# A change to a kernel

A Trainium2 kernel in Tile. Each change is traced through the code before it is run; then its result is given, and at the end why.

## The inputs

From the reference program:

~~~python
D_MODEL = 1024
BATCH = 1
SEQ = 512
DEPTH = 2
GRID_W = 64
CTX_LEN = 256
D_MIX = D_MODEL
CONV_W = D_MIX // 4
CONV_GROUPS = 4
CONV_K = 31
GLA_W = D_MIX // 4
GLA_HEADS = 4
GLA_DV = GLA_W // GLA_HEADS
GLA_DK = GLA_DV // 2
GLA_RANK = 16
GLA_GATE_NORM = 16.0
GLA_CHUNK = 64
ATT_W = D_MIX - CONV_W - GLA_W
HEAD_DIM = 64
N_HEADS = ATT_W // HEAD_DIM
N_KV_HEADS = 2
Q_BLOCK = 128
ROPE_BASE = 10000.0
ROT_FREQS = HEAD_DIM // 4
D_FF = 2816
N_MOD = 9
EPS = 1e-6
IN_SIZES = (CONV_W, CONV_W, GLA_HEADS * GLA_DK, GLA_HEADS * GLA_DK, GLA_W, GLA_W,
            GLA_RANK, GLA_RANK, ATT_W, N_KV_HEADS * HEAD_DIM, N_KV_HEADS * HEAD_DIM)
IN_WIDTH = sum(IN_SIZES)
kernel_name = "hymba_style_conv_gla_gqa_macaron_dit"
_drawn_inputs = setup_inputs
def setup_inputs(seed: int = 0) -> dict:
    key = jax.random.key(seed)
    ks = jax.random.split(key, 20)
    nrm = lambda k, shape, s: jax.random.normal(k, shape, jnp.float32) * s
    D = D_MODEL
    return {
        "x": nrm(ks[0], (BATCH, SEQ, D), 1.0),
        "c": nrm(ks[1], (BATCH, D), 1.0),
        "ctx": nrm(ks[2], (BATCH, CTX_LEN, D), 1.0),
        "c_ctx": nrm(ks[3], (D,), 1.0),
        "w_ada": nrm(ks[4], (DEPTH, D, N_MOD * D), 0.5 * D ** -0.5),
        "b_ada": nrm(ks[5], (DEPTH, N_MOD * D), 0.02),
        "g_norm": 1.0 + nrm(ks[6], (DEPTH, 3, D), 0.02),
        "w_ffn_in": nrm(ks[7], (DEPTH, 2, D, 2 * D_FF), D ** -0.5),
        "w_ffn_out": nrm(ks[8], (DEPTH, 2, D_FF, D), D_FF ** -0.5),
        "w_in": nrm(ks[9], (DEPTH, D, IN_WIDTH), D ** -0.5),
        "w_out": nrm(ks[10], (DEPTH, D_MIX, D), D_MIX ** -0.5),
        "w_dw": nrm(ks[11], (DEPTH, CONV_K, CONV_W), CONV_K ** -0.5),
        "b_dw": nrm(ks[12], (DEPTH, CONV_W), 0.02),
        "conv_norm_g": 1.0 + nrm(ks[13], (DEPTH, CONV_W), 0.02),
        "conv_norm_b": nrm(ks[14], (DEPTH, CONV_W), 0.02),
        "w_gla_gate": nrm(ks[15], (DEPTH, 2, GLA_RANK, GLA_HEADS * GLA_DK), GLA_RANK ** -0.5),
        "b_gla_gate": nrm(ks[16], (DEPTH, 2, GLA_HEADS * GLA_DK), 0.1),
        "gla_norm_g": 1.0 + nrm(ks[17], (DEPTH, GLA_HEADS, GLA_DV), 0.02),
        "q_norm_g": 1.0 + nrm(ks[18], (DEPTH, HEAD_DIM), 0.02),
        "k_norm_g": 1.0 + nrm(ks[19], (DEPTH, HEAD_DIM), 0.02),
    }
def setup_inputs(seed=0):
    import zlib
    import numpy as np
    out = dict(_drawn_inputs(seed))
    spreads = {}
    factors = {'ctx': 2.811,
     'g_norm': 6.318,
     'b_dw': 43.465,
     'conv_norm_g': 64.0,
     'conv_norm_b': 64.0,
     'b_gla_gate': 8.0,
     'gla_norm_g': 8.0,
     'q_norm_g': 8.0,
     'k_norm_g': 8.0}
    for name, (base, spread) in spreads.items():
        noise = np.random.default_rng([zlib.crc32(name.encode()), seed]).standard_normal(out[name].shape)
        drawn = base * np.exp(spread * noise) if base else spread * noise
        out[name] = __import__('jax').numpy.asarray(drawn.astype(out[name].dtype))
    for name, factor in factors.items():
        out[name] = (out[name] * factor).astype(out[name].dtype)
    return out
~~~

## The kernel

This version passes the check below. Parts that the changes do not touch are left out, as marked.

~~~python
import itertools
from contextlib import ExitStack
import concourse.bass as bass
import concourse.tile as tile
from concourse import mybir
from concourse._compat import with_exitstack
F32 = mybir.dt.float32
F32R = mybir.dt.float32r
I32 = mybir.dt.int32
AF = mybir.ActivationFunctionType
ALU = mybir.AluOpType
AX = mybir.AxisListType
PSUM = bass.MemoryType.PSUM
P = 128
D = 1024
KT = D // P
NX = 512
NCT = 256
T = NX + NCT
DEPTH = 2
FT = 22
N_MOD = 9
CONV_K = 31
EPS = 1e-6
TOKW = 416
O_BADA = 0
O_GN = 72
O_WDW = O_GN + 24
O_BDW = O_WDW + 62
O_CNG = O_BDW + 2
O_CNB = O_CNG + 2
O_GLG = O_CNB + 2
O_QN = O_GLG + 2
O_KN = O_QN + 1
O_WG = O_KN + 1
CSTW = O_WG + 256
G_ID = 0
G_CEN = 128
G_UF = 256
G_UB = 384
G_SF = 512
G_SB = 640
G_COS = 768
G_SIN = 1280
G_HM = 1792
G_SEL = 1796
G_UM = 1798
G_ONE = 1926
GLBW = 1928
SEGX = (0, NX)
SEGC = (NX, NCT)
HW = T + 2
SLOTS = {"a": 4, "b": 4, "c": 2, "d": 6, "A": 8, "E": 5, "F": 4, "v": 1, "q": 2, "m": 2}
HOLD = 2
ORDER = ['k001k1coos2oo2r', 'k101ock0o2323soro']
PD = [1, 1, 1, 1, 1, 2, 2, 2]
POOL = 3
GN = [13, 16, 18, 19, 22, 24]
TAPS = 16
TP = 0
CP = 6
NS = [1, 4, 5]
HK = 2
HS = [3, 4, 5, 6]
FU = [0]
PU = 8
APS = 0
PA = [7, -1]
FK = 7
ONE = 2
LE = 0
OT = 0
FS = [2, 2]
FP = 1
FN = 2
FSTEP = 1
AM = 0
LA = 2
@with_exitstack
def backbone_kernel(ctx: ExitStack, tc: tile.TileContext, xT_d, cT_d, wada_d, w1_d, w2_d, wt_d, wk_d, wo_d,
                    cst_d, glb_d, out_d):
    nc = tc.nc
    const = ctx.enter_context(tc.tile_pool(name="const", bufs=1))
    wp = ctx.enter_context(tc.tile_pool(name="wp", bufs=1))
    sp = ctx.enter_context(tc.tile_pool(name="sp", bufs=1))
    sm = ctx.enter_context(tc.tile_pool(name="sm", bufs=4))
    big = ctx.enter_context(tc.tile_pool(name="big", bufs=2, space=PSUM))
    sml = ctx.enter_context(tc.tile_pool(name="sml", bufs=2, space=PSUM))
    park = ctx.enter_context(tc.tile_pool(name="park", bufs=1, space=bass.MemoryType.DRAM))
    glb = const.tile([P, GLBW], F32, name="glb")
    cst = [const.tile([P, CSTW], F32, name=f"cst{l}") for l in range(DEPTH)]
    mods = [const.tile([P, 2, N_MOD * KT], F32, name=f"mods{l}") for l in range(DEPTH)]
    gs = [const.tile([P, 2, 3 * KT], F32, name=f"gs{l}") for l in range(DEPTH)]
    sc = const.tile([P, KT, 2], F32, name="sc")
    one32 = const.tile([P, 32], F32, name="one32")
    ident = glb[:, G_ID:G_ID + P]
    ones = glb[:, G_ONE:G_ONE + 1]
    sel2 = glb[:, G_SEL:G_SEL + 2]
    uf = [glb[:, G_UF:G_UF + P], glb[:, G_UB:G_UB + P]]
    um = [glb[:, G_UM:G_UM + 64], glb[:, G_UM + 64:G_UM + P]]
    us = [glb[:, G_SF:G_SF + P], glb[:, G_SB:G_SB + P]]
    cen = glb[:, G_CEN:G_CEN + P]
    cos = glb[:, G_COS:G_COS + NX]
    sin = glb[:, G_SIN:G_SIN + NX]
    hm = glb[:, G_HM:G_HM + 4]
    def slot(tag, name, shape=(P, T), dt=F32):
        return sp.tile(list(shape), dt, tag=tag, name=name, bufs=SLOTS[tag[0]])
    def htiles(g, name, n=T):
        hh = [slot(("aaaacddd"[k]) + g, f"{name}h{k}", (P, n), F32R) for k in range(KT)]
        hl = [slot(("bbbbcddd"[k]) + g, f"{name}l{k}", (P, n), F32R) for k in range(KT)]
        return hh, hl
    def bigt(name):
        return big.tile([P, 1024], F32, tag="big", name=name)
    def smlt(name, shape=(P, 512), tag="sml"):
        return sml.tile(list(shape), F32, tag=tag, name=name, bufs=2 if tag == "sml" else 1)
    def load_split(src, n=1024):
        r = wp.tile([P, 1024], F32, tag="raw", name="raw", bufs=2)
        nc.sync.dma_start(out=r[:, :n], in_=src)
        hi = wp.tile([P, 1024], F32R, tag="whi", name="whi", bufs=3)
        lo = wp.tile([P, 1024], F32R, tag="wlo", name="wlo", bufs=3)
        nc.scalar.copy(out=hi[:, :n], in_=r[:, :n])
        nc.vector.tensor_tensor(out=lo[:, :n], in0=r[:, :n], in1=hi[:, :n].bitcast(F32), op=ALU.subtract)
        return hi, lo
    def split(hi, lo, src):
        nc.scalar.copy(out=hi, in_=src)
        nc.vector.tensor_tensor(out=lo, in0=src, in1=hi.bitcast(F32), op=ALU.subtract)
    def rsqrt(v, n, room=None):
        y = sm.tile([P, 12], F32, tag="rsq_y", name="rsq_y")[:, :n]
        if room is None:
            nv = sm.tile([P, 12], F32, tag="rsq_n", name="rsq_n")[:, :n]
            a = sm.tile([P, 12], F32, tag="rsq_a", name="rsq_a")[:, :n]
        else:
            nv, a = room[:, :n], room[:, 16:16 + n]
        nc.vector.tensor_scalar(out=a.bitcast(I32), in0=v.bitcast(I32), scalar1=1, scalar2=None,
                                op0=ALU.logical_shift_right)
        nc.vector.tensor_scalar(out=nv, in0=v, scalar1=-0.5, scalar2=None, op0=ALU.mult)
        nc.vector.tensor_scalar(out=y.bitcast(I32), in0=a.bitcast(I32), scalar1=-1.0,
                                scalar2=float(0x5F3759DF), op0=ALU.mult, op1=ALU.add)
        for _ in range(3):
            nc.vector.tensor_tensor(out=a, in0=nv, in1=y, op=ALU.mult)
            nc.vector.tensor_tensor(out=a, in0=a, in1=y, op=ALU.mult)
            nc.vector.scalar_tensor_tensor(out=y, in0=a, scalar=1.5, in1=y, op0=ALU.add, op1=ALU.mult)
        return y
    def ada_out(l, m, nv, ps, nr, r0):
        sb = slot("F", "adasb", (P, 512))
        nc.scalar.copy(out=sb[:nr], in_=ps[:nr])
        yield
        pt = smlt("adapt", (P, 4, P))
        for s in range(4):
            nc.tensor.transpose(out=pt[:, s, :nr], in_=sb[:nr, s * P:(s + 1) * P], identity=ident[:nr, :nr])
        for v in range(nv):
# ... lines 152 to 164 left out
    def ada(l, m, tags):
        nv = 1 if l == DEPTH - 1 and m >= 5 else 2
        ps = None
        accs = []
        for half in range(2):
            acc = [slot("qm"[v], "adacc", (P, 512)) for v in range(nv)]
            for k in range(KT):
                r = slot(tags, "adaw", (P, 512))
                nc.sync.dma_start(out=r, in_=wada_d[l, m, k, :, half * 512:(half + 1) * 512])
                for v in range(nv):
                    t = acc[v] if k == 0 else slot("F", "adat", (P, 512))
                    nc.scalar.activation(out=t, in_=r, func=AF.Copy, scale=sc[:, k, v:v + 1])
                    if k:
                        nc.vector.tensor_tensor(out=acc[v], in0=acc[v], in1=t, op=ALU.add)
                if k < KT - 1:
                    yield
            accs.append(acc)
            yield
        ps = smlt("adaps", tag="ao")
        for half in range(2):
            for v in range(nv):
                j = nv * half + v
                nc.tensor.matmul(out=ps[32 * j:32 * j + 32, :], lhsT=one32, rhs=accs[half][v], start=True, stop=True)
        for _ in ada_out(l, m, nv, ps, 64 * nv, lambda v: (32 * v, 32 * nv)):
            pass
        yield
    def ada_first(l):
        cT = slot("c2", "cT", (P, KT, 2))
        nc.sync.dma_start(out=cT, in_=cT_d)
        nc.sync.dma_start(out=cst[l], in_=cst_d[l])
        nc.sync.dma_start(out=glb[:, :P], in_=glb_d[:, :P])
        nc.sync.dma_start(out=glb[:, G_ONE:], in_=glb_d[:, G_ONE:])
        spad = slot("c2", "spad", (P, KT, 32))
        nc.vector.memset(spad, 0.0)
        nc.scalar.activation(out=sc, in_=cT, func=AF.Silu)
        nc.vector.tensor_copy(out=spad[:, :, 0:2], in_=sc)
        ps = [smlt("adaps", tag=g) for g in ("ao", "pj")]
        tags = itertools.cycle(["a2"] * 4 + ["b2"] * 4 + ["d2"] * 6 + ["E"] * 5 + ["a1"] * 0)
        for m in (1, 0):
            for k in range(KT):
                for half in range(2):
                    r = slot(next(tags), "adaw", (P, 512))
                    nc.sync.dma_start(out=r, in_=wada_d[l, m, k, :, half * 512:(half + 1) * 512])
                    nc.tensor.matmul(out=ps[m][32 * half:32 * half + 32, :], lhsT=spad[:, k, :], rhs=r,
                                     start=(k == 0), stop=(k == KT - 1))
                if m == 0:
                    yield
            yield from ada_out(l, m, 2, ps[m], 64, lambda v: (v, 32))
            yield
    def chain(*gens):
        for g in gens:
            yield from g
    def advance(gen, n=1):
        for _ in range(n):
            if next(gen, StopIteration) is StopIteration:
                return
    xt = [None] * KT
    class Stats:
        def __init__(self):
            self.acc = slot("v", "acc")
            self.last = {}
        def square(self, seg, k):
            t0, n = seg
            if k == 0:
                nc.scalar.activation(out=self.acc[:, t0:t0 + n], in_=xt[k][:, t0:t0 + n], func=AF.Square)
                return
            s = slot("F", "sq")
            nc.scalar.activation(out=s[:, :n], in_=xt[k][:, t0:t0 + n], func=AF.Square)
            if k < KT - 1 or ONE >> self.wide & 1:
                eng = nc.gpsimd if POOL >> (t0 == 0) & 1 and (k < KT - 1 or LE) else nc.vector
                eng.tensor_tensor(out=self.acc[:, t0:t0 + n], in0=self.acc[:, t0:t0 + n], in1=s[:, :n], op=ALU.add)
            else:
                self.last[t0] = s
        def sums(self, seg):
            t0, n = seg
            s = self.last.get(t0)
            nt = n // P
            srcs = [self.acc[:, t0:t0 + n]] + ([] if s is None else [s[:, :n]])
            if self.wide:
                st = bigt("st")
                rb = st[:, 512:1024]
            else:
                st, rb = smlt("st"), None
            for i, src in enumerate(srcs):
                for t in range(nt):
                    nc.tensor.matmul(out=st[:, t:t + 1], lhsT=src[:, t * P:(t + 1) * P], rhs=ones,
                                     start=(i == 0 and t == 0), stop=(i == len(srcs) - 1 and t == nt - 1), skip_group_check=True)
            if self.wide:
                var = st[:, 16:16 + nt]
            else:
                var = sm.tile([P, 4], F32, tag="var", name="var")[:, :nt]
            nc.vector.tensor_scalar(out=var, in0=st[:, :nt], scalar1=1.0 / D, scalar2=EPS,
                                    op0=ALU.mult, op1=ALU.add)
            return rsqrt(var, nt, st[:, 32:64] if self.wide else None), rb
        def spread(self, seg, sums=None):
            r, rb = self.sums(seg) if sums is None else sums
            nt = seg[1] // P
            rb = smlt("rb") if rb is None else rb
            for t in range(nt):
                nc.tensor.transpose(out=rb[:, t * P:(t + 1) * P], in_=r[:, t:t + 1].to_broadcast([P, P]),
                                    identity=ident)
            return rb
    class Norm(Stats):
        wide = True
        def __init__(self, l, j, g):
            super().__init__()
            self.l, self.j, self.g = l, j, g
            self.hh = None
            self.pending = iter(())
        def feed(self, seg, k):
            self.square(seg, k)
            if seg == SEGX:
                advance(self.pending, PD[k])
            if k == KT - 1:
                advance(self.pending, KT)
                self.pending = self.finish(seg)
                if seg == SEGX:
                    advance(self.pending, KT + 3)
        def finish(self, seg):
            l, j = self.l, self.j
            t0, n = seg
            v = 0 if t0 < NX else 1
            if self.hh is None:
                self.hh, self.hl = htiles(self.g, "n")
            s = self.sums(seg)
            yield
            yield
            rb = self.spread(seg, s)
            yield
            for k in range(KT):
                a = slot("E", "nrm")
                hi, lo = self.hh[k][:, t0:t0 + n], self.hl[k][:, t0:t0 + n]
                shift = mods[l][:, v, 3 * j * KT + k:3 * j * KT + k + 1]
                nc.vector.scalar_tensor_tensor(out=a[:, :n], in0=xt[k][:, t0:t0 + n],
                                               scalar=gs[l][:, v, j * KT + k:j * KT + k + 1], in1=rb[:, :n],
                                               op0=ALU.mult, op1=ALU.mult)
                nc.scalar.activation(out=hi, in_=a[:, :n], func=AF.Identity, bias=shift)
                nc.vector.scalar_tensor_tensor(out=lo, in0=a[:, :n], scalar=shift, in1=hi.bitcast(F32), op0=ALU.add,
                                               op1=ALU.subtract)
                yield
    class Scale(Stats):
        wide = False
        hold = False
        def __init__(self, l, j, g):
            super().__init__()
            self.l, self.j = l, j
            o = "21"[int(g) - 1]
            self.due = []
            self.hh, self.hl = htiles(g, "s", HW)
            self.rb = slot("c" + o, "rb", (P, HW))
            nc.vector.memset(self.rb[:, NX:NX + 2], 1.0)
        def shifts(self):
            for k in range(KT):
                split(self.hh[k][:, NX:NX + 2], self.hl[k][:, NX:NX + 2],
                      mods[self.l][:, :, 3 * self.j * KT + k])
        def feed(self, seg, k):
            l, j = self.l, self.j
            t0, n = seg
            v, c0 = (0, 0) if t0 < NX else (1, 2)
            x, g = xt[k][:, t0:t0 + n], gs[l][:, v, j * KT + k:j * KT + k + 1]
            hi, lo = self.hh[k][:, t0 + c0:t0 + c0 + n], self.hl[k][:, t0 + c0:t0 + c0 + n]
            nc.scalar.activation(out=hi, in_=x, func=AF.Copy, scale=g)
            nc.vector.scalar_tensor_tensor(out=lo, in0=x, scalar=g, in1=hi.bitcast(F32), op0=ALU.mult,
                                           op1=ALU.subtract)
            if not self.hold:
                if k == PA[self.j // 2]:
                    self.flush()
                self.square(seg, k)
                if k == KT - 1:
                    self.due.append(seg)
                    if PA[self.j // 2] < 0:
                        self.flush()
        def flush(self):
            sums = [self.sums(seg) for seg in self.due]
            for seg, r in zip(self.due, sums):
                self.put(seg, r)
            self.due = []
        def put(self, seg, sums=None):
            t0, n = seg
            c0 = 0 if t0 < NX else 2
            rb = self.spread(seg, sums)
            nc.scalar.copy(out=self.rb[:, t0 + c0:t0 + c0 + n], in_=rb[:, :n])
    def mm3(outs, w, m, segs, first, last):
        for o, (t0, n) in zip(outs, segs):
            nc.tensor.matmul(out=o, lhsT=w[0], rhs=m[0][:, t0:t0 + n], start=first, stop=False)
        for o, (t0, n) in zip(outs, segs):
            nc.tensor.matmul(out=o, lhsT=w[0], rhs=m[1][:, t0:t0 + n], start=False, stop=False)
        for o, (t0, n) in zip(outs, segs):
            nc.tensor.matmul(out=o, lhsT=w[1], rhs=m[0][:, t0:t0 + n], start=False, stop=last)
    def add_gated(l, mod, d, seg, o):
        t0, n = seg
        v = 0 if t0 < NX else 1
        x = xt[d][:, t0:t0 + n]
        nc.vector.scalar_tensor_tensor(out=x, in0=o[:, :n], scalar=mods[l][:, v, mod * KT + d:mod * KT + d + 1],
                                       in1=x, op0=ALU.mult, op1=ALU.add)
    def ffn(l, i, nm, segs, g, fill, per_up, first_up, after, ends, head=None):
        j = 2 * i
        hh, hl, rb = nm.hh, nm.hl, nm.rb
        o = "21"[int(g) - 1]
        nt = sum(n for _, n in segs) + 2
        cols, p0 = ([(0, 386), (386, 384)], 126) if len(segs) == 2 else ([(0, 256), (256, 258)], 256)
        def mm_up(outs, w, k, cols):
            ks = slice(k * P, (k + 1) * P)
            mm3(outs, (w[0][:, ks], w[1][:, ks]), (hh[k], hl[k]), cols, k == 0, k == KT - 1)
        def up(f, uv):
            for t in (f, FT + f)[len(uv):]:
                w = load_split(w1_d[l, i, t])
                p = bigt("up")
                for k in range(KT):
                    mm_up([p[:, p0 + t0:p0 + t0 + n] for t0, n in cols], w, k, cols)
                    if k == FK:
                        nm.flush()
                uv.append(evac(f, t, [(p, 0, p0, nt)]))
            sil, u = uv
            nc.vector.tensor_tensor(out=sil[:, :nt], in0=u[:, :nt], in1=sil[:, :nt], op=ALU.mult)
            gh = slot("a" + o, "gh", (P, HW), F32R)
            gl = slot("b" + o, "gl", (P, HW), F32R)
            split(gh[:, :nt], gl[:, :nt], sil[:, :nt])
            return gh, gl
        def up_head():
            ps = [bigt("up") for _ in range(2)]
            for half, p in enumerate(ps):
                for k in range(KT):
                    mm_up([p[:, p0 + t0:p0 + t0 + n] for t0, n in cols], head.w[half], k, cols)
                    head.step(half, k)
            w = load_split(w1_d[l, i, 1])
            (t0, n0), (t1, n1) = cols
            q = [smlt("up", tag="pj"), smlt("up")]
            for k in range(KT):
                mm_up([q[0][:, :n0]], w, k, [(t0, n0)])
                if k == 1:
                    sh = head.shifts()
            uv = [[], []]
            for k in range(KT):
                p, v = ps[k // 4], head.w[k // 4]
                ks = slice(k * P, (k + 1) * P)
                small = []
                for kk in (2 * k % KT, 2 * k % KT + 1):
                    vs = slice(kk * P, (kk + 1) * P)
                    small += [(v[0][:, vs], sh[0][:, kk]), (v[0][:, vs], sh[1][:, kk]), (v[1][:, vs], sh[0][:, kk])]
                for b, (wb, mb) in enumerate(((0, hh), (0, hl), (1, hh))):
                    nc.tensor.matmul(out=q[1][:, :n1], lhsT=w[wb][:, ks], rhs=mb[k][:, t1:t1 + n1],
                                     start=(k == 0 and b == 0), stop=(k == KT - 1 and b == 2))
                    for c, (ws, ss) in enumerate(small[2 * b:2 * b + 2]):
                        nc.tensor.matmul(out=p[:, p0 + NX:p0 + NX + 2], lhsT=ws, rhs=ss, start=False,
                                         stop=True, skip_group_check=True)
                if k % 4 == 3:
                    uv[0].append(evac(0, k // 4 * FT, [(p, 0, p0, nt)]))
            uv[1].append(evac(1, 1, [(q[0], t0, 0, n0), (q[1], t1, 0, n1)]))
            return uv
        def evac(f, t, parts):
            a = slot("E", "upv", (P, HW))
            for p, t0, c0, n in parts:
                nc.vector.tensor_tensor(out=a[:, t0:t0 + n], in0=p[:, c0:c0 + n], in1=rb[:, t0:t0 + n], op=ALU.mult)
            for v, (t0, n) in enumerate(segs):
                c = slice(t0 + 2 * v, t0 + 2 * v + n)
                nc.scalar.activation(out=a[:, c], in_=a[:, c], func=AF.Silu if t == f else AF.Identity,
                                     bias=a[:, NX + v:NX + v + 1])
            return a
        def down_seg(w, g, d, seg, tail=False):
            t0, n = seg
            if t0 == 0 or not tail:
                tags = ("sml",) if t0 == 0 and len(segs) == 2 else ("pj", "ao") if t0 else ("sml", "pj", "sml", "ao")
                o = smlt("dn", tag=tags[d % len(tags)])
            else:
                o = bigt("dn") if d % 4 > 1 else smlt("dn", tag=("pj", "ao")[d % 2])
            ds = slice(d * P, (d + 1) * P)
            for q in range(len(w)):
                mm3([o[:, :n]], (w[q][0][:, ds], w[q][1][:, ds]), g[q], [(t0 if t0 < NX else t0 + 2, n)], q == 0,
                    q == len(w) - 1)
            add_gated(l, 3 * j + 2, d, seg, o)
        def down(c, g, tail):
            w = [load_split(w2_d[l, i, 2 * c + q]) for q in range(2)]
            if not tail:
                for d in range(KT):
                    for seg in segs:
                        down_seg(w, g, d, seg)
            else:
                for seg in ends:
                    for d in range(KT):
                        down_seg(w, g, d, seg, True)
                        after(seg, d)
        prev = None
        uv = [[], []]
        if head is not None:
            with tc.manual_schedule(engines={mybir.EngineType.PE}):
                uv = up_head()
        for c in range(FT // 2):
            g = []
            for q in range(2):
                g.append(up(2 * c + q, uv[q] if c == 0 else []))
                advance(fill, first_up[2 * c + q] if 2 * c + q < len(first_up) else per_up)
            if prev is not None:
                down(c - 1, prev, False)
            prev = g
        down(FT // 2 - 1, prev, True)
    PJ = ("pj", "ao")
    SWAP = [(i + 16) % 32 for i in range(32)]
    def col(l, o):
        return cst[l][:, o:o + 1]
    def mix(l, nm, last, gr, new_norm, ends):
        hh, hl = nm.hh, nm.hl
        o_ = "21"[int(gr) - 1]
        gB, gC, gG, gD = "d" + o_, "a" + o_, "b" + o_, "c" + o_
        own = [SEGX] if last else [SEGX, SEGC]
        both = [SEGX, SEGC]
        no = sum(n for _, n in own)
        nto = no // P
        def proj(m, segs, evac, step=KT, tag=None):
            whi, wlo = load_split(wt_d[l, m])
            for seg in segs:
                p = smlt("pj", tag=tag) if tag else pjt("pj")
                for k in range(KT):
                    ks = slice(k * P, (k + 1) * P)
                    mm3([p[:, :seg[1]]], (whi[:, ks], wlo[:, ks]), (hh[k], hl[k]), [seg], k == 0, k == KT - 1)
                    if (k + 1) % step == 0 and k < KT - 1:
                        yield
                evac(p[:, :seg[1]], slice(seg[0], seg[0] + seg[1]))
                yield
        def pair(a, b, *more):
            todo = (a, b) + more
            gens = [proj(m, [SEGC, SEGX] if segs == both else segs, ev, 1) for m, segs, ev in todo]
            for g, (_, segs, _) in zip(gens, todo):
                if segs == both:
                    advance(g, KT)
            for _ in range(KT):
                advance(gens[0])
                advance(gens[1])
            for g in gens[2:]:
                advance(g, KT)
        flip = itertools.count()
        solo = []
        def pjt(name):
            return smlt(name, tag=PJ[1 if solo else next(flip) % 2])
        def run(gen):
            for _ in gen:
                pass
        def stats(src, nt, st):
            st = st[:, :16].rearrange("p (t h) -> p t h", h=2)
            for t in range(nt):
                nc.tensor.matmul(out=st[:, t, :], lhsT=src[:, t * P:(t + 1) * P], rhs=sel2, start=True, stop=True)
            return st
        def inv_rms(st, nt):
            var = sm.tile([P, 12], F32, tag="var12", name="var12")
            nc.vector.tensor_scalar(out=var[:, :2 * nt], in0=st[:, :nt, :].rearrange("p t h -> p (t h)"),
                                    scalar1=1.0 / 64, scalar2=EPS, op0=ALU.mult, op1=ALU.add)
            return rsqrt(var[:, :2 * nt], 2 * nt)
        def spread(r, nt):
            rb = bigt("spread")
            w = slot("F", "rexp", (P, 12, 64))
            nc.scalar.copy(out=w[:, :2 * nt, :], in_=r.unsqueeze(2).to_broadcast([P, 2 * nt, 64]))
            wv = w.rearrange("p a b -> p (a b)")
            for t in range(nt):
                nc.tensor.transpose(out=rb[:, t * P:(t + 1) * P], in_=wv[:, t * P:(t + 1) * P], identity=ident)
            return rb
        pk = park.tile([P, KT, T], F32, name=f"park{l}", tag=f"park{l}")
        for k in range(KT):
            nc.sync.dma_start(out=pk[:, k, :no], in_=xt[k][:, :no])
        hx = [slot("E", f"hx{c}", (P, NX + 30)) for c in range(2)]
        hc = None if last else slot("E", "hc", (P, 2, NCT + 30))
        for c in range(2):
            nc.gpsimd.memset(hx[c][:, 0:15], 0.0)
            nc.gpsimd.memset(hx[c][:, NX + 15:NX + 30], 0.0)
            if not last:
                nc.gpsimd.memset(hc[:, c, 0:15], 0.0)
                nc.gpsimd.memset(hc[:, c, NCT + 15:NCT + 30], 0.0)
        cv = []
        def conv_in(c):
            sg = slot(gG, "sg")
            cv.append(slot("E", "cacc"))
            def ev_gate(p, s, sg=sg):
                nc.scalar.activation(out=sg[:, s], in_=p, func=AF.Sigmoid)
            def ev_val(p, s, sg=sg, c=c):
                dst = hx[c][:, 15:15 + NX] if s.start == 0 else hc[:, c, 15:15 + NCT]
                nc.vector.tensor_tensor(out=dst, in0=sg[:, s], in1=p, op=ALU.mult)
            return (4 + c, own, ev_gate), (2 + c, own, ev_val)
        kT = slot(gC, "kT")
        qT = slot(gC, "qT")
        kq = ((1, both, lambda p, s: nc.scalar.copy(out=kT[:, s], in_=p)),
              (0, own, lambda p, s: nc.scalar.activation(out=qT[:, s], in_=p, func=AF.Copy, scale=32 ** -0.5)))
        kl = slot("F", "kl", dt=F32R)
        kh = slot("F", "kh", dt=F32R)
        kx, tmp = kl.bitcast(F32), kh.bitcast(F32)
        def ev_k(p, s):
            nc.scalar.activation(out=kx[:, s], in_=p, func=AF.Copy, scale=col(l, O_KN))
            nc.scalar.activation(out=tmp[:, s], in_=p, func=AF.Square)
# ... lines 551 to 568 left out
        for t in range(6):
# ... lines 570 to 572 left out
            gk = sm.tile([P, 32], F32, tag="gk", name="gk")
# ... lines 574 to 577 left out
        def vtok(t):
            return vt[t // 3][:, t % 3, :]
# ... lines 580 to 595 left out
        def lat(t, d):
            return la[t // 3][:, t % 3, d * P:(d + 1) * P]
# ... lines 598 to 612 left out
        for d in range(2):
# ... lines 614 to 618 left out
            dc = sm.tile([P, 12], F32, tag=f"dec{d}", name=f"dec{d}", bufs=1)
# ... lines 620 to 707 left out
        def gate(a):
            def ev_r(p, s):
                sr = slot("F", "sr", (P, 512))
                n = s.stop - s.start
                nc.scalar.activation(out=sr[:, :n], in_=p, func=AF.Silu)
                nc.vector.tensor_tensor(out=oT[a][:, s], in0=oT[a][:, s], in1=sr[:, :n], op=ALU.mult)
            run(proj(6 + a, own, ev_r))
        def rope(x, sh):
            nc.vector.stream_shuffle(out=sh[:, :NX], in_=x[:, :NX], mask=SWAP)
            nc.gpsimd.tensor_tensor(out=sh[:, :NX], in0=sh[:, :NX], in1=sin, op=ALU.mult)
            nc.gpsimd.tensor_tensor(out=x[:, :NX], in0=x[:, :NX], in1=cos, op=ALU.mult)
            nc.vector.tensor_tensor(out=x[:, :NX], in0=x[:, :NX], in1=sh[:, :NX], op=ALU.add)
        def copy_rows(dst, d0, src, s0, n):
            nc.sync.dma_start(out=dst[d0:d0 + 64, :n].bitcast(F32), in_=src[s0:s0 + 64, :n].bitcast(F32))
        K2, Q2, NRQ = [], {}, {}
# ... lines 723 to 743 left out
        def queries(m, step=KT):
# ... lines 745 to 747 left out
            def ev_q(p, s):
                nc.scalar.activation(out=x[:, s], in_=p, func=AF.Copy, scale=col(l, O_QN))
                nc.scalar.activation(out=tmp[:, s], in_=p, func=AF.Square)
# ... lines 751 to 757 left out
            NRQ[m] = sm.tile([P, 12], F32, tag=f"rq{m}", name=f"rq{m}", bufs=1)
# ... lines 759 to 782 left out
        def mixed():
            for t, s in zip((mh, ml), htiles(gr, "m")):
                t.extend(s)
            for a in range(2):
                split(mh[2 + a][:, :no], ml[2 + a][:, :no], oT[a][:, :no])
# ... lines 788 to 827 left out
        def keys(t):
            ks = both if t < 4 else [SEGC]
            return ks, ks[0][0], sum(n for _, n in ks)
        def scores(m, t, e):
            ks, k0, nk = keys(t)
            if (t, e) == (0, 0):
                sums[m] = sm.tile([P, 12], F32, tag="sums", name="sums", bufs=2)
# ... lines 835 to 843 left out
            mn = sm.tile([P, 1], F32, tag="mn", name="mn")
# ... lines 845 to 894 left out
        late = {}
# ... lines 896 to 908 left out
        def fill_q(i):
            if not fq:
                return
            for _ in range(FN):
                if next(fq[0][1], StopIteration) is StopIteration:
                    del fq[0]
                    if not fq:
                        solo.clear()
                        mixed()
                    return
# ... lines 919 to 938 left out
        for k in range(KT):
            xt[k] = slot("A", f"xt{k}")
            nc.sync.dma_start(out=xt[k][:, :no], in_=pk[:, k, :no])
        nx = new_norm()
        ot = itertools.count()
        def out_seg(w, d, seg):
            t0, n = seg
            if OT == 0:
                o = smlt("op", tag=("sml" if t0 == 0 else "pj"))
            elif OT == 1:
                o = smlt("op", tag=("sml" if t0 == 0 else ("pj", "ao")[d % 2]))
            elif OT == 2:
                o = smlt("op", tag=("sml", "pj", "sml", "ao")[next(ot) % 4])
            else:
                o = smlt("op", tag=("sml", "sml", "pj", "ao")[next(ot) % 4])
            for k in range(KT):
                ks = slice(k * P, (k + 1) * P)
                mm3([o[:, :n]], (w[0][:, ks], w[1][:, ks]), (mh[k], ml[k]), [seg], k == 0, k == KT - 1)
            add_gated(l, 5, d, seg, o)
            nx.feed(seg, d)
        hold = HOLD
        for d in range(KT - hold):
            w = load_split(wo_d[l, d])
            for seg in ends:
                out_seg(w, d, seg)
        ws = [load_split(wo_d[l, KT - hold + i]) for i in range(hold)]
        for seg in ends:
            for i in range(hold):
                out_seg(ws[i], KT - hold + i, seg)
        return nx
    nc.vector.memset(one32, 1.0)
    nc.vector.memset(mods[DEPTH - 1][:, 1, 5 * KT:], 0.0)
    first = ada_first(0)
    advance(first, 2)
    nm = Scale(0, 0, "1")
    class Head:
        def __init__(self):
            self.w = [load_split(w1_d[0, 0, 0])]
            self.sums = []
            nm.hold = True
            for k in range(KT):
                xt[k] = slot("A", f"xt{k}")
                nc.sync.dma_start(out=xt[k], in_=xT_d[:, k, :])
                if k == HK:
                    self.w.append(load_split(w1_d[0, 0, FT]))
            for k in range(KT):
                for t in (nm.hh[k], nm.hl[k]):
                    nc.vector.tensor_scalar(out=t[:, NX:NX + 2], in0=one32[:, :2], scalar1=0.0, scalar2=None,
                                            op0=ALU.mult)
        def step(self, half, k):
            if half:
                advance(first)
                if k in HS:
                    i = HS.index(k)
                    seg = (SEGX, SEGC)[i % 2]
                    if i < 2:
                        self.sums.append(nm.sums(seg))
                    else:
                        nm.put(seg, self.sums[i % 2])
                if k == KT - 1:
                    advance(first)
        def shifts(self):
            advance(first, 2)
            sh = [sm.tile([P, KT, 2], F32R, tag=f"sh{i}", name=f"sh{i}", bufs=1) for i in range(2)]
            split(sh[0], sh[1], mods[0][:, :, :KT].rearrange("p v k -> p k v"))
            nm.shifts()
            return sh
    head = Head()
    for k in range(KT):
        for seg in [SEGX, SEGC]:
            nm.feed(seg, k)
    for seg in [SEGX, SEGC]:
        for k in range(KT):
            nm.square(seg, k)
    nc.sync.dma_start(out=glb[:, P:G_ONE], in_=glb_d[:, P:G_ONE])
    nc.sync.dma_start(out=cst[1], in_=cst_d[1])
    def shifted(s):
        s.shifts()
        return s
    both = [SEGX, SEGC]
    half = [(0, 256), (256, 256)]
    g = "1"
    for l in range(DEPTH):
        last = l == DEPTH - 1
        o = "21"[int(g) - 1]
        nxt = Norm(l, 1, g)
        todo = range(2, N_MOD) if l == 0 else (5, 6, 7, 8)
        fill = chain(*[ada(l, m, "d" + o) for m in todo])
        ffn(l, 0, nm, both, g, fill, PU if l == 0 else 3, FU if l == 0 else (), nxt.feed, [SEGC, SEGX],
            head if l == 0 else None)
        advance(fill, 1000)
        nm = mix(l, nxt, last, g, lambda: shifted(Scale(l, 2, o)), half if last else both)
        g, o = o, g
        if not last:
            fill = chain(*[ada(1, m, "d" + o) for m in range(5)])
            lazy = []
            def after(seg, d):
                if not lazy:
                    advance(fill, 1000)
                    lazy.append(shifted(Scale(l + 1, 0, g)))
                lazy[0].feed(seg, d)
            ffn(l, 1, nm, both, g, fill, 4, (), after, both)
            nm = lazy[0]
        else:
            def store(seg, d):
                t0, n = seg
                nc.sync.dma_start(out=out_d[:, d, t0:t0 + n], in_=xt[d][:, t0:t0 + n])
            ffn(l, 1, nm, [SEGX], g, iter(()), 0, (), store, [SEGX])
def _layout(inputs):
    import numpy as np
    f = np.ascontiguousarray
    g = {k: np.asarray(v) for k, v in inputs.items()}
    r = {}
    xT = np.concatenate([g["x"][0].T, g["ctx"][0].T], axis=1)
    r["xT"] = f(xT.reshape(KT, P, T).transpose(1, 0, 2))
    r["cT"] = f(np.stack([g["c"][0], g["c_ctx"]], axis=1).reshape(KT, P, 2).transpose(1, 0, 2))
    r["wada"] = f(g["w_ada"].reshape(DEPTH, KT, P, N_MOD, D).transpose(0, 3, 1, 2, 4))
    r["w1"] = f(g["w_ffn_in"].reshape(DEPTH, 2, KT, P, 2 * FT, P).transpose(0, 1, 4, 3, 2, 5)
                .reshape(DEPTH, 2, 2 * FT, P, D))
    r["w2"] = f(g["w_ffn_out"].reshape(DEPTH, 2, FT, P, D))
    ar = np.arange
    cols = np.concatenate(
        [ar(512, 768), ar(0, 512), ar(1024, 1280), ar(1824, 1952)]
        + [np.concatenate([1312 + 64 * m + ar(64), 1312 + 64 * (4 + m) + ar(64)]) for m in range(4)])
    wt = g["w_in"][:, :, cols]
    nm = len(cols) // P
    r["wt"] = f(wt.reshape(DEPTH, KT, P, nm, P).transpose(0, 3, 2, 1, 4).reshape(DEPTH, nm, P, D))
    cols = np.concatenate([ar(768, 1024), ar(1952, 2080), ar(1280, 1312)])
    wk = g["w_in"][:, :, cols]
# ... lines 1068 to 1073 left out
    for l in range(DEPTH):
# ... lines 1075 to 1080 left out
        c[:, O_QN] = np.tile(g["q_norm_g"][l], 2)
        c[:, O_KN] = np.tile(g["k_norm_g"][l], 2)
# ... lines 1083 to 1086 left out
    r["glb"] = _consts()
    return r
def _consts():
    import numpy as np
# ... lines 1091 to 1107 left out
    b[:, G_SEL:G_SEL + 2] = (i[:, None] // 64) == np.arange(2)[None]
    lo = (i % 64)[:, None], np.arange(64)[None, :]
    b[:, G_UM:G_UM + 64] = lo[0] <= lo[1]
    b[:, G_UM + 64:G_UM + P] = lo[0] >= lo[1]
    b[:, G_ONE] = 1.0
    return b
def kernel(**inputs):
    import numpy as np
    import concourse.bacc as bacc
    from concourse.bass_utils import run_bass_kernel_spmd
    nc = bacc.Bacc("TRN2", target_bir_lowering=False, num_devices=1)
    arrays, args = {}, []
    for name, a in _layout(inputs).items():
        arrays[f"in_{name}_dram"] = a
        args.append(nc.dram_tensor(f"in_{name}_dram", a.shape, mybir.dt.from_np(a.dtype), kind="ExternalInput").ap())
    args.append(nc.dram_tensor("out_0_dram", (P, KT, NX), F32, kind="ExternalOutput").ap())
    with tile.TileContext(nc) as tc:
        backbone_kernel(tc, *args)
    r = run_bass_kernel_spmd(nc, [arrays], core_ids=[0])
    o = r.results[0]["out_0_dram"]
    return np.ascontiguousarray(o.transpose(2, 1, 0).reshape(1, NX, D))
~~~

## The check

Each version is built for the chip and then run in the instruction-level simulator with its race detector on. The run must end, and the outputs must be finite and agree with the reference within bounds. A version can fail by a data race, a semaphore race, a deadlock, NaN or inf, wrong values, a read of memory that it has not written, or a refusal by the build. The simulator fills memory that was never written with NaN and refuses most reads of bytes that still belong to an earlier tile. Tile gives a tile its slot at its first write; tiles of one tag take their slots in the order in which the code first writes them, while other ready work may be reordered; a deadlock over slots is found when the kernel is built.

## Change 1, to the kernel above

~~~diff
--- before.py
+++ after.py
@@ -53,7 +53,7 @@
 SLOTS = {"a": 4, "b": 4, "c": 2, "d": 6, "A": 8, "E": 5, "F": 4, "v": 1, "q": 2, "m": 2}
 HOLD = 2
 ORDER = ['k001k1coos2oo2r', 'k101ock0o2323soro']
-PD = [1, 1, 1, 1, 1, 2, 2, 2]
+PD = [1, 1, 1, 2, 2, 2, 1, 0]
 POOL = 3
 GN = [13, 16, 18, 19, 22, 24]
 TAPS = 16
@@ -76,6 +76,8 @@
 FSTEP = 1
 AM = 0
 LA = 2
+TAILC = ("pj", "ao", "sml", "sml", "big", "big")
+TAILX = ("sml", "pj", "sml", "ao")
 @with_exitstack
 def backbone_kernel(ctx: ExitStack, tc: tile.TileContext, xT_d, cT_d, wada_d, w1_d, w2_d, wt_d, wk_d, wo_d,
                     cst_d, glb_d, out_d):
@@ -114,13 +116,31 @@
     def smlt(name, shape=(P, 512), tag="sml"):
         return sml.tile(list(shape), F32, tag=tag, name=name, bufs=2 if tag == "sml" else 1)
     def load_split(src, n=1024):
-        r = wp.tile([P, 1024], F32, tag="raw", name="raw", bufs=2)
-        nc.sync.dma_start(out=r[:, :n], in_=src)
-        hi = wp.tile([P, 1024], F32R, tag="whi", name="whi", bufs=3)
-        lo = wp.tile([P, 1024], F32R, tag="wlo", name="wlo", bufs=3)
-        nc.scalar.copy(out=hi[:, :n], in_=r[:, :n])
-        nc.vector.tensor_tensor(out=lo[:, :n], in0=r[:, :n], in1=hi[:, :n].bitcast(F32), op=ALU.subtract)
+        hi = wp.tile([P, 1024], F32R, tag="whi", name="whi", bufs=4)
+        lo = wp.tile([P, 1024], F32R, tag="wlo", name="wlo", bufs=4)
+        r = lo[:, :n].bitcast(F32)
+        nc.sync.dma_start(out=lo[:, :n], in_=src.bitcast(F32R))
+        nc.scalar.copy(out=hi[:, :n], in_=r)
+        nc.vector.tensor_tensor(out=lo[:, :n], in0=r, in1=hi[:, :n].bitcast(F32), op=ALU.subtract)
         return hi, lo
+    class Halves:
+        def __init__(self, parts):
+            self.parts = parts
+        def __getitem__(self, at):
+            c = at[1]
+            b = c.start // 512
+            return self.parts[b][at[0], c.start - 512 * b:c.stop - 512 * b]
+    def load_halves(src, tags):
+        his, los = [], []
+        for b in range(2):
+            hi, lo = [slot(tags, n, (P, 512), F32R) for n in ("whi", "wlo")]
+            r = lo.bitcast(F32)
+            nc.sync.dma_start(out=lo, in_=src[:, 512 * b:512 * b + 512].bitcast(F32R))
+            nc.scalar.copy(out=hi, in_=r)
+            nc.vector.tensor_tensor(out=lo, in0=r, in1=hi.bitcast(F32), op=ALU.subtract)
+            his.append(hi)
+            los.append(lo)
+        return Halves(his), Halves(los)
     def split(hi, lo, src):
         nc.scalar.copy(out=hi, in_=src)
         nc.vector.tensor_tensor(out=lo, in0=src, in1=hi.bitcast(F32), op=ALU.subtract)
@@ -279,7 +299,7 @@
                 advance(self.pending, KT)
                 self.pending = self.finish(seg)
                 if seg == SEGX:
-                    advance(self.pending, KT + 3)
+                    advance(self.pending, KT + 2)
         def finish(self, seg):
             l, j = self.l, self.j
             t0, n = seg
@@ -287,7 +307,6 @@
             if self.hh is None:
                 self.hh, self.hl = htiles(self.g, "n")
             s = self.sums(seg)
-            yield
             yield
             rb = self.spread(seg, s)
             yield
@@ -421,29 +440,42 @@
                 nc.scalar.activation(out=a[:, c], in_=a[:, c], func=AF.Silu if t == f else AF.Identity,
                                      bias=a[:, NX + v:NX + v + 1])
             return a
-        def down_seg(w, g, d, seg, tail=False):
+        def down_mm(o, w, g, d, seg, qs, nq):
             t0, n = seg
-            if t0 == 0 or not tail:
-                tags = ("sml",) if t0 == 0 and len(segs) == 2 else ("pj", "ao") if t0 else ("sml", "pj", "sml", "ao")
-                o = smlt("dn", tag=tags[d % len(tags)])
-            else:
-                o = bigt("dn") if d % 4 > 1 else smlt("dn", tag=("pj", "ao")[d % 2])
             ds = slice(d * P, (d + 1) * P)
-            for q in range(len(w)):
+            for q in qs:
                 mm3([o[:, :n]], (w[q][0][:, ds], w[q][1][:, ds]), g[q], [(t0 if t0 < NX else t0 + 2, n)], q == 0,
-                    q == len(w) - 1)
-            add_gated(l, 3 * j + 2, d, seg, o)
-        def down(c, g, tail):
+                    q == nq - 1)
+        def down(c, g):
             w = [load_split(w2_d[l, i, 2 * c + q]) for q in range(2)]
-            if not tail:
-                for d in range(KT):
-                    for seg in segs:
-                        down_seg(w, g, d, seg)
-            else:
-                for seg in ends:
-                    for d in range(KT):
-                        down_seg(w, g, d, seg, True)
+            for d in range(KT):
+                for seg in segs:
+                    tags = ("pj", "ao") if seg[0] else ("sml",) if len(segs) == 2 else ("sml", "pj", "sml", "ao")
+                    o = smlt("dn", tag=tags[d % len(tags)])
+                    down_mm(o, w, g, d, seg, range(2), 2)
+                    add_gated(l, 3 * j + 2, d, seg, o)
+        def down_end(c, g):
+            w = [load_halves(w2_d[l, i, 2 * c], "d" + o)] + [load_split(w2_d[l, i, 2 * c + q]) for q in range(1, 4)]
+            def room(tag):
+                return bigt("dn") if tag == "big" else smlt("dn", tag=tag)
+            for si, seg in enumerate(ends):
+                tags = TAILC if seg[0] else TAILX
+                done = 0
+                if si == 0:
+                    done = len(tags)
+                    os_ = []
+                    for d in range(done):
+                        os_.append(room(tags[d]))
+                        down_mm(os_[d], w, g, d, seg, range(3), 4)
+                    for d in range(done):
+                        down_mm(os_[d], w, g, d, seg, range(3, 4), 4)
+                        add_gated(l, 3 * j + 2, d, seg, os_[d])
                         after(seg, d)
+                for d in range(done, KT):
+                    p = room(tags[d % len(tags)])
+                    down_mm(p, w, g, d, seg, range(4), 4)
+                    add_gated(l, 3 * j + 2, d, seg, p)
+                    after(seg, d)
         prev = None
         uv = [[], []]
         if head is not None:
@@ -455,9 +487,11 @@
                 g.append(up(2 * c + q, uv[q] if c == 0 else []))
                 advance(fill, first_up[2 * c + q] if 2 * c + q < len(first_up) else per_up)
             if prev is not None:
-                down(c - 1, prev, False)
+                if c < FT // 2 - 1:
+                    down(c - 1, prev)
+                else:
+                    down_end(c - 1, prev + g)
             prev = g
-        down(FT // 2 - 1, prev, True)
     PJ = ("pj", "ao")
     SWAP = [(i + 16) % 32 for i in range(32)]
     def col(l, o):
@@ -1024,7 +1058,7 @@
         nxt = Norm(l, 1, g)
         todo = range(2, N_MOD) if l == 0 else (5, 6, 7, 8)
         fill = chain(*[ada(l, m, "d" + o) for m in todo])
-        ffn(l, 0, nm, both, g, fill, PU if l == 0 else 3, FU if l == 0 else (), nxt.feed, [SEGC, SEGX],
+        ffn(l, 0, nm, both, g, fill, PU if l == 0 else 4, FU if l == 0 else (), nxt.feed, [SEGC, SEGX],
             head if l == 0 else None)
         advance(fill, 1000)
         nm = mix(l, nxt, last, g, lambda: shifted(Scale(l, 2, o)), half if last else both)
@@ -1037,7 +1071,7 @@
                     advance(fill, 1000)
                     lazy.append(shifted(Scale(l + 1, 0, g)))
                 lazy[0].feed(seg, d)
-            ffn(l, 1, nm, both, g, fill, 4, (), after, both)
+            ffn(l, 1, nm, both, g, fill, 5, (), after, both)
             nm = lazy[0]
         else:
             def store(seg, d):
~~~

### Trace

1. The diff, hunk by hunk.
   - `PD` is redistributed over k.
   - `TAILC` and `TAILX` add lists of PSUM tags.
   - `load_split` drops `raw`, gives `whi`/`wlo` four buffers, and makes the DMA land in `lo`, typed F32R.
   - `Halves`/`load_halves` load one w2 block into four `d` slots of (P, 512).
   - `Norm.feed` advances KT + 2, and `finish` loses one yield.
   - `down_seg` becomes `down_mm`, `down` handles the non-tail chunks, and `down_end` merges the last two chunks over four q.
   - The loop calls `down_end` at c = 10.
   - `per_up` goes from 3 to 4 and from 4 to 5.

2. `PD` and `finish`. Does the SEGC normalisation still finish in time? After the edit, the first resume does `sums`, the second `spread`, and the third to tenth do k = 0..7, which is ten resumes. The new `PD` sums to 1+1+1+2+2+2+1+0 = 10. At k = 7 of SEGX, `advance(self.pending, KT)` drains anything left before `self.pending` is replaced. The SEGX generator then gets KT + 2 = 10 resumes. All eight tiles of both segments are written, so this closes on the count.

3. `load_split` space and reads. `raw` freed 2 × 4096 bytes, and one more `whi` and one more `wlo` add 2 × 4096, so the pool keeps its size. `nc.scalar.copy(out=hi[:, :n], in_=r)` reads the DMA bytes through a view of `lo`. The subtract reads `r` and `hi` and writes `lo` over the same addresses. It needs `hi`, so it follows the copy, and Tile records the overlap. Exact in-place access with identical patterns has no shifted halves. If the DMA moves the float32 bytes unchanged, the values equal the old lo.

4. `load_split` DMA operand. The new line is `nc.sync.dma_start(out=lo[:, :n], in_=src.bitcast(F32R))`. Is this legal for the issuing engine? The destination dtype is float32r and the source is bitcast to float32r, so the two names agree. The Trainium skill's DMA page ties casting during DMA to the GpSimd software path, enforced at build time. It also says that a float32r source is taken as float32, so a float32r destination always counts as a cast. By that rule this transfer is float32 to float32r, a cast, and `nc.sync` is the SP hardware path, which has no cast. The bitcast of the source does not help, because the source is read as float32 anyway.

5. The removed line, by contrast, was `nc.sync.dma_start(out=r[:, :n], in_=src)` with `raw` typed F32, so no cast existed. `copy_rows`, kept from the passing version, puts `.bitcast(F32)` on both sides of its sync DMA. In the new code the F32 view `r` is defined just above, yet the DMA does not use it. `load_halves` repeats the form: `nc.sync.dma_start(out=lo, in_=src[...].bitcast(F32R))`. The first occurrence is traced in `Head.__init__`, at `load_split(w1_d[0, 0, 0])`, so no branch avoids it. The question stays open against the kernel, and the rule of step 4 points to a refusal.

6. `Halves` indexing. For d = 3, `ds` = 384:512, b = 0, columns 384:512. For d = 4, `ds` = 512:640, b = 1, columns 0:128. For d = 7, b = 1, columns 384:512. No slice crosses 512.

7. The `d` slots in `down_end`. `"d" + o` uses the enclosing `o`, since `down_end` binds only `p` and `os_`. Four of six slots hold w2 halves until the end. `Norm` and the new `Scale` take their `d` tiles from group g, the other group. The remaining claimant is `fill`. One `ada` takes 2 × 8 + 1 = 17 resumes. Five of them need 85 against 22 × 5 = 110, four need 68 against 88, and seven need 119 against 21 × 8 = 168 from f = 1 on. `fill` is spent before `down_end`, so no new contention arises there.

8. The `a`/`b` slots. At c = 10, `prev + g` holds gh and gl of f = 18, 19, 20, 21, which is four of each against four slots. `down(8, ...)` ran at c = 9, and its readers release f = 16 and 17 before f = 20 and 21 need their slots. `down_end` starts at `2 * c` with c = 9, so it loads w2 blocks 18 to 21 in the same order.

9. PSUM in `down_end`. For `ends` starting with SEGC, `TAILC` opens pj, ao, two sml and two big tiles at once: 1 + 1 + 2 + 2 × 2 = 8 banks, each tag at its limit. Could a later request cycle? The closing loop runs q = 3 for each tile in turn and then `add_gated` reads it. `Norm.sums` asks for `bigt("st")` only when SEGX feeding begins, after all SEGC tiles are read. With d = 6, tags[0] = pj, whose earlier tile is already drained. `TAILX` opens sml, pj, sml, ao. `Scale.flush` asks for sml only at SEGC k = 7, long after these are drained. No wait points back at itself.

10. Accumulation flags. `down_mm(range(3), 4)` starts at q = 0 and never stops. `range(3, 4)` has first False and last at q = 3. Each open group has its own tile and so its own bank, and no other group's first matmul clears its bits. For `big`, only columns 0 to 255 are used, within one bank.

11. The `w` buffers. `down_end` holds three `load_split` pairs of four. `up_head` holds three: two of `head.w` and one new. `mix` with `ws` needs two. None exceeds four. Left out are the w loads inside `queries` and the rest; their calls cannot be judged here.

12. Weighing. The schedule, slots, PSUM banks and arithmetic all close. The one open fault is the float32r destination on the sync queue, met while the kernel is built and on every schedule. Against it stands only that source and destination bear the same dtype name, which a looser builder might accept as a plain copy. The forecast is a refusal by the build at the first `load_split`.

Verdict before the run: the build refuses it (chance of passing: 36 in 100).

### Result

The version was refused by the build.

~~~text
ValueError: only gpsimd can initiate dmas that cast (dtypes that differ, or float32r to float32r), but attempted to cast in_=AP(tensor=DRamTensorHandle(name='in_w1_dram', shape=VecI64([2, 2, 44, 128, 1024]), dtype=dt.float32r, base_partition=0, manual_sbuf_range=None, manual_base_name=None, donated_from=None), offset=0, ap=[[1024, 128], [1, 1024]], const_val=None, runtime_checks=(), dep_tracking_offset=None) to out=AP(tensor=Tile(name='wlo_176', shape=VecI64([128, 1024]), dtype=dt.float32r, base_partition=0, manual_sbuf_range=None, manual_base_name=None, donated_from=None), offset=0, ap=[[1024, 128], [1, 1024]], const_val=None, runtime_checks=(), dep_tracking_offset=None)
  line 1159, in kernel: backbone_kernel(tc, *args)
  line 1040, in backbone_kernel: head = Head()
  line 1010, in __init__: self.w = [load_split(w1_d[0, 0, 0])]
  line 122, in load_split: nc.sync.dma_start(out=lo[:, :n], in_=src.bitcast(F32R))
~~~

## Trying a fix

Step 4 found this fault: the message shows in_w1_dram as float32r going to wlo_176, also float32r, through nc.sync at line 122, which Head.__init__ reaches first. The same form stands in load_halves. Both DMAs have to use the F32 view r and the unbitcast source.

~~~diff
--- before.py
+++ after.py
@@ -120,5 +120,5 @@
         lo = wp.tile([P, 1024], F32R, tag="wlo", name="wlo", bufs=4)
         r = lo[:, :n].bitcast(F32)
-        nc.sync.dma_start(out=lo[:, :n], in_=src.bitcast(F32R))
+        nc.sync.dma_start(out=r, in_=src)
         nc.scalar.copy(out=hi[:, :n], in_=r)
         nc.vector.tensor_tensor(out=lo[:, :n], in0=r, in1=hi[:, :n].bitcast(F32), op=ALU.subtract)
@@ -136,5 +136,5 @@
             hi, lo = [slot(tags, n, (P, 512), F32R) for n in ("whi", "wlo")]
             r = lo.bitcast(F32)
-            nc.sync.dma_start(out=lo, in_=src[:, 512 * b:512 * b + 512].bitcast(F32R))
+            nc.sync.dma_start(out=r, in_=src[:, 512 * b:512 * b + 512])
             nc.scalar.copy(out=hi, in_=r)
             nc.vector.tensor_tensor(out=lo, in0=r, in1=hi.bitcast(F32), op=ALU.subtract)
~~~

Both transfers become float32 to float32 over the same bytes, as in copy_rows, so the sync queue has no cast. The later subtract still writes lo as F32R before any matmul reads it. Space and slot counts stay as they were. What remains is a fault the early refusal hid: the eight PSUM banks opened in down_end, the four d slots, or the F32 view of an F32R tile. Each closes by count, so a pass is likelier than not. Chance of passing: 83 in 100.

The patched version was refused by the build.

~~~text
DOES NOT COMPILE: [INTERNAL_ERROR] [NCC_INLA001] Unhandled exception with message: === BIR verification failed ===
Reason: Instruction output is consumed by FP32r matmult I-302 but is not rounded to FP32r
Instruction: I-177
Opcode: DMACopy
Instruction Source: (DMACopy: I-177)Source Kernel "kernel:"File "kernel.py",line 122
Output index: 0
Argument AP:
Access Pattern: [[1024,128],[1,1024]]
Offset: 0
Memory Location: {wlo_176}@SB<0,45728>(128x4096)#Internal DebugInfo: <wlo_176||[128, 1024]>
[cut]
~~~

### A second try, on top of the first

The first cause was right: the cast refusal is gone, and a second rule it hid now shows. Instruction I-177, the DMACopy of line 122, writes wlo_176, which FP32r matmult I-302 consumes. Every writer of such a tile must round to FP32r, and the later rounding subtract into lo does not excuse the DMA, which cannot round. The change set this off by dropping `raw` and landing the weights in `lo`. The bytes must land in a plain F32 tile of their own. `load_halves` has the same slip and needs the same staging. Pools counted from the printed tiles leave likely under 4096 bytes, so two `raw` buffers must take back the fourth `whi` and `wlo`. `down_end` and `up_head` hold three pairs each, so three suffice.

~~~diff
--- before.py
+++ after.py
@@ -117,7 +117,7 @@
         return sml.tile(list(shape), F32, tag=tag, name=name, bufs=2 if tag == "sml" else 1)
     def load_split(src, n=1024):
-        hi = wp.tile([P, 1024], F32R, tag="whi", name="whi", bufs=4)
-        lo = wp.tile([P, 1024], F32R, tag="wlo", name="wlo", bufs=4)
-        r = lo[:, :n].bitcast(F32)
+        hi = wp.tile([P, 1024], F32R, tag="whi", name="whi", bufs=3)
+        lo = wp.tile([P, 1024], F32R, tag="wlo", name="wlo", bufs=3)
+        r = wp.tile([P, 1024], F32, tag="raw", name="raw", bufs=2)[:, :n]
         nc.sync.dma_start(out=r, in_=src)
         nc.scalar.copy(out=hi[:, :n], in_=r)
@@ -135,5 +135,5 @@
         for b in range(2):
             hi, lo = [slot(tags, n, (P, 512), F32R) for n in ("whi", "wlo")]
-            r = lo.bitcast(F32)
+            r = wp.tile([P, 1024], F32, tag="raw", name="raw", bufs=2)[:, :512]
             nc.sync.dma_start(out=r, in_=src[:, 512 * b:512 * b + 512])
             nc.scalar.copy(out=hi, in_=r)
~~~

Only the rounding copy and subtract now write `hi` and `lo`; the DMA writes F32 `raw`, as in the passing version. The weight pool keeps 2 + 3 + 3 = 8 buffers of 4096 bytes. In `down_end` the four `d` halves stay, and its three pairs fill `whi` and `wlo` exactly, all taken after the earlier pairs' matmuls in program order, so no slot cycle appears. The rest of the change, chiefly the eight open banks, is still unrun and carries the remaining risk. Chance of passing: 87 in 100.

The patched version passed the check.

The pass confirms that F32 staging through `raw` meets both build rules, with `down_end` in place. It cures the fault for the check; `load_halves` is mended too. Given up are the fourth `whi` and `wlo` buffers and the removal of `raw`. That this was needed for space is a guess that includes left-out tiles. "The bytes must land in a plain F32 tile of their own" is too strong: a casting GpSimd DMA was not tried. "Every writer of such a tile must round to FP32r" is wider than the message, which names one DMA output that a matmul is found to consume. In the passing kernel `ev_k` writes the F32 view `kx` of the F32R tile `kl`; the lines that show how `kl` is used afterwards are left out. The patched version was not run on a chip.

## Why change 1 failed

Two rules decide the case. By the builder's message and the Trainium skill's DMA page, a DMA that casts may be issued only from GpSimd, and a float32r destination always casts. By the compiler's verifier, as its message applies it to this DMA from a kernel input, an output that an FP32r matmul is found to consume has to be rounded to FP32r; here a plain DMA into `lo` fails this although the subtract later overwrites the same bytes. Before the change the F32 tile `raw` met both: the DMA wrote only `raw`, while `nc.scalar.copy` and `nc.vector.tensor_tensor` wrote `hi` and `lo` as F32R.

On a chip. The build refuses this version, so no program exists and nothing reaches a chip.

The trace in hindsight. Step 4 decided the first refusal, and step 5 found the right first call. Step 5's hint, that the DMA could use the F32 view `r`, was the first try, and it is not enough.

Step 3 followed the in-place reads and values but did not ask who may write a tile that an FP32r matmul reads. Step 12 therefore counted one open fault where there were two.

Step 7 has a false reason: "`down_end` binds only `p` and `os_`". It also binds `w`, `room`, `si`, `seg`, `tags`, `done` and `d`; `o` is not among them, so its conclusion holds. The other counts agree on recount: 10 resumes, 17 per `ada`, 8 banks.

The results settle step 12's doubt about a looser builder. The pass of the patched version bears out the slots and PSUM of `down_end` with three `whi` and three `wlo` buffers, and step 11's largest count is also three. It says nothing of the same code with four. The loads inside `queries`, which step 11 left unjudged, passed with three as well.

To carry over. When a change drops a float32 staging tile and lets a DMA write a float32r tile directly, check two things. The issuing engine: equal dtype names do not make it a plain copy, and only GpSimd may issue it. And the rounding: a float32 view of the destination removes the cast, but the DMA then writes without rounding. Where, as here, the DMA comes from a kernel input and the compiler finds that an FP32r matmul consumes that output, it refuses the build, and here an in-place rounding write between the two did not help.
